# A change to a kernel

A Trainium2 kernel in Tile. Each change is traced through the code before it is run; then its result is given, and at the end why.

## The inputs

From the reference program:

~~~python
D_MODEL = 2048
BATCH = 1
SEQ = 256
DEPTH = 2
N_A_LAYERS = (DEPTH + 1) // 2
N_B_LAYERS = DEPTH - N_A_LAYERS
RET_HEADS = 8
RET_DK = D_MODEL // RET_HEADS
RET_DV = 2 * RET_DK
RET_VDIM = RET_HEADS * RET_DV
RET_CHUNK = 128
ROPE_BASE = 10000.0
GN_EPS = 1e-5
ATT_HEADS = 16
ATT_DH = D_MODEL // ATT_HEADS
MOBA_BLOCK = 256
MOBA_TOPK = 3
MOBA_QCHUNK = 16
REL_BUCKETS = 32
REL_MAX_DIST = 1024
D_FF = 4 * D_MODEL
PLE_DIM = 256
RMS_EPS = 1e-6
NEG_INF = -1e30
kernel_name = "yoco_retention_moba_hybrid"
_drawn_inputs = setup_inputs
def setup_inputs(seed: int = 0) -> dict:
    key = jax.random.key(seed)
    ks = jax.random.split(key, 20)
    f32 = jnp.float32
    def normal(k, shape, fan_in):
        return jax.random.normal(k, shape, f32) * (fan_in ** -0.5)
    def gain(k, shape):
        return 1.0 + 0.02 * jax.random.normal(k, shape, f32)
    ret_cols = 2 * D_MODEL + 2 * RET_VDIM
    return {
        "x": jax.random.normal(ks[0], (BATCH, SEQ, D_MODEL), f32),
        "p": jax.random.normal(ks[1], (DEPTH, BATCH, SEQ, PLE_DIM), f32),
        "ret_norm_g": gain(ks[2], (N_A_LAYERS, D_MODEL)),
        "ret_w_in": normal(ks[3], (N_A_LAYERS, D_MODEL, ret_cols), D_MODEL),
        "ret_w_out": normal(ks[4], (N_A_LAYERS, RET_VDIM, D_MODEL), RET_VDIM),
        "kv_norm_g": gain(ks[5], (D_MODEL,)),
        "w_kv": normal(ks[6], (D_MODEL, 2 * D_MODEL), D_MODEL),
        "att_norm_g": gain(ks[7], (N_B_LAYERS, D_MODEL)),
        "att_w_q": normal(ks[8], (N_B_LAYERS, D_MODEL, D_MODEL), D_MODEL),
        "att_w_o": normal(ks[9], (N_B_LAYERS, D_MODEL, D_MODEL), D_MODEL),
        "rel_bias": 0.5 * jax.random.normal(ks[10], (REL_BUCKETS, ATT_HEADS), f32),
        "mlp_norm_g": gain(ks[11], (DEPTH, D_MODEL)),
        "mlp_w_up": normal(ks[12], (DEPTH, D_MODEL, D_FF), D_MODEL),
        "mlp_w_down": normal(ks[13], (DEPTH, D_FF, D_MODEL), D_FF),
        "ple_norm_g": gain(ks[14], (DEPTH, D_MODEL)),
        "ple_w_up": normal(ks[15], (DEPTH, PLE_DIM, D_MODEL), PLE_DIM),
        "ple_w_gate": normal(ks[16], (DEPTH, D_MODEL, D_MODEL), D_MODEL),
        "final_norm_g": gain(ks[17], (D_MODEL,)),
    }
def setup_inputs(seed=0):
    import zlib
    import numpy as np
    out = dict(_drawn_inputs(seed))
    spreads = {}
    factors = {'kv_norm_g': 8.0,
     'att_norm_g': 8.0,
     'mlp_norm_g': 2.77,
     'ple_norm_g': 42.32,
     'final_norm_g': 8.08}
    for name, (base, spread) in spreads.items():
        noise = np.random.default_rng([zlib.crc32(name.encode()), seed]).standard_normal(out[name].shape)
        drawn = base * np.exp(spread * noise) if base else spread * noise
        out[name] = __import__('jax').numpy.asarray(drawn.astype(out[name].dtype))
    for name, factor in factors.items():
        out[name] = (out[name] * factor).astype(out[name].dtype)
    return out
~~~

## The kernel

This version passes the check below. Parts that the changes do not touch are left out, as marked.

~~~python
import math
from itertools import zip_longest
import numpy as np
import concourse.bacc as bacc
import concourse.bass as bass
import concourse.tile as tile
from concourse import mybir
from concourse.bass_utils import run_bass_kernel_spmd
F32 = mybir.dt.float32
F32R = mybir.dt.float32r
I32 = mybir.dt.int32
AF = mybir.ActivationFunctionType
ALU = mybir.AluOpType
AX = mybir.AxisListType
P = 128
S = 256
D = 2048
KD = D // P
DEPTH = 2
RH, RDK, RDV = 8, 256, 512
RV = RH * RDV
AH, DH = 16, 128
GH = 4
FF = 4 * D
FH = FF // 2
PD = 256
RMS_EPS = 1e-6
GN_EPS = 1e-5
NEG = -1e30
UC = 1024
LEAD = 4
LOOK = 4
SOON = 3
HOLD = 4
WARM = 9
FILL = 5
BR = 32
UPLEAD = 6
FAST = (3, 5, 7, 9, 11, 13)
MLP_ORDER = range(16)
RET_FAST = range(10, 16)
RET_ORDER = (0, 1, 2, 10, 3, 11, 4, 12, 5, 13, 6, 14, 7, 15, 8, 9)
RAWS = 3
RING = 3
G_RET, G_MLP0, G_PLE0, G_KV, G_ATT, G_MLP1, G_PLE1, G_FIN = range(8)
def order_a(tiles, per, lead):
    out = [(n, u) for u in range(per) for n in range(lead)]
    return out + [(n, u) for n in range(lead, tiles) for u in range(per)]
def pack(units):
    u = units.reshape(-1, 2, P, UC).transpose(0, 2, 1, 3)
    return u
def cut_a(w, lead):
    k, n = w.shape
    per, tiles = k // UC, n // P
    u = w.reshape(per, 8, P, tiles, P).transpose(3, 0, 2, 1, 4)
    u = u.reshape(tiles, per, P, UC)
    return np.stack([u[a, b] for a, b in order_a(tiles, per, lead)])
def cut_b(w):
    k, n = w.shape
    u = w.reshape(k // 256, 2, P, n // 512, 512).transpose(3, 0, 2, 1, 4)
    return u.reshape(-1, P, UC)
def cut_s(w):
    u = w.reshape(-1, 2, P, 2, 512).transpose(0, 1, 3, 2, 4).reshape(-1, 4, P, 512)[:, [0, 3, 2, 1]]
    return u.reshape(-1, 2, 2, P, 512).transpose(0, 1, 3, 2, 4).reshape(-1, P, UC)
def cut_d(w):
    u = w.reshape(4, 4, P, 2, 2, P).transpose(0, 3, 2, 4, 1, 5)
    return u.reshape(-1, P, UC)
class Core:
    def __init__(self, nc, tc, pools, io):
        self.nc, self.tc, self.io = nc, tc, io
        self.cp, self.wp, self.sp, self.pp = pools
        self.units, self.slots, self.tasks = [], [], {}
        self.pairs, self.prep, self.loaded, self.spent = [], [], 0, 0
    def begin(self, src, pair):
        s = {"first": len(self.units), "pair": len(self.pairs)}
        self.pairs.append({"src": src, "pair": pair})
        self.slots.append(s)
        return s
    def unit(self, src, j, mm):
        i = len(self.units)
        if j % 2 == 0:
            self.begin(src, j // 2)
        s = self.slots[-1]
        if i > 1:
            self.prep.append((i - (SOON if i < 12 + SOON else LOOK), lambda: self.narrow(s, j % 2)))
        self.units.append(lambda: mm(s["h"][:, j % 2], s["l"][:, j % 2]))
        return i
    def at(self, i, fn):
        self.tasks.setdefault(i, []).append(fn)
    def load(self, p):
        t = p["raw"] = self.wp.tile([P, 2, UC], F32, name="raw", tag="raw", bufs=RAWS)
        self.nc.sync.dma_start(t, self.io[p["src"]][p["pair"]])
    def loads(self):
        while self.loaded < min(len(self.pairs), self.spent + RAWS):
            self.load(self.pairs[self.loaded])
            self.loaded += 1
    def operand(self, s):
        for n in "hl":
            s[n] = self.wp.tile([P, 2, UC], F32R, name=f"w{n}", tag=f"w{n}", bufs=RING)
    def narrow(self, s, u):
        raw = self.pairs[s["pair"]]["raw"]
        if u == 0:
            self.operand(s)
        self.split(s["h"][:, u], s["l"][:, u], raw[:, u])
        self.spent += u
    def wide(self, s, src, n):
        self.operand(s)
        h, l = (s[x].rearrange("p a b -> p (a b)")[:, :n] for x in "hl")
        self.split(h, l, src.rearrange("p a b -> p (a b)")[:, :n])
    def run(self):
        for fn in self.tasks.pop(-1, []):
            fn()
        self.prep.reverse()
        for i, mm in enumerate(self.units):
            self.loads()
            while self.prep and self.prep[-1][0] <= i:
                self.prep.pop()[1]()
                self.loads()
            mm()
            for fn in self.tasks.pop(i, []):
                fn()
        while self.tasks:
            for fn in self.tasks.pop(min(self.tasks)):
                fn()
    def steps(self, i, gen, each=1):
        if not next(gen, True):
            self.at(i + 1, lambda: self.more(i + 1, gen, each))
    def more(self, i, gen, each):
        for _ in range(each):
            if next(gen, True):
                return
        self.at(i + 1, lambda: self.more(i + 1, gen, each))
    def bank(self, name, tag="mm", bufs=4):
        return self.pp.tile([P, 512], F32, name=name, tag=tag, bufs=bufs)
    def aux(self, name):
        return self.bank(name, "aux", 2)
    def slot(self, name, shape=(P, 512), dt=F32):
        return self.sp.tile(list(shape), dt, name=name, tag="s")
    def small(self, name):
        return self.slot(name, (P, S))
    def mm_a(self, ps, wh, wl, rhs, first, last, turned=False):
        mm = self.nc.tensor.matmul
        cut = [slice(k * P, (k + 1) * P) for k in range(8)]
        for low in (True, False) if turned else (False, True):
            for k, c in enumerate(cut):
                end = last and k == 7 and low != turned
                if low:
                    mm(ps[:, S:], wl[:, c], rhs[k][:, :S], start=False, stop=end)
                else:
                    mm(ps, wh[:, c], rhs[k], start=first and k == 0, stop=end)
    def phase_a(self, name, src, base, tiles, per, lead, rhs, evac):
        banks = {}
        for j, (n, u) in enumerate(order_a(tiles, per, lead)):
            def mm(wh, wl, n=n, u=u):
                if u == 0:
                    banks[n] = self.bank(f"{name}{n}", *(("y", 2) if 4 <= n < lead else ()))
                self.mm_a(banks[n], wh, wl, [rhs(u * 8 + k) for k in range(8)], u == 0, u == per - 1, u % 2 == 1)
            i = self.unit(src, base + j, mm)
            if u == per - 1:
                self.at(i, lambda n=n, i=i: self.steps(i, evac(n, banks.pop(n))))
    def phase_d(self, name, src, rhs, evac):
        banks = {}
        for u in range(4):
            for v in range(2):
                def mm(wh, wl, u=u, v=v):
                    m = self.nc.tensor.matmul
                    for n in (2 * v, 2 * v + 1):
                        if u == 0:
                            banks[n] = self.bank(f"{name}{n}")
                        ps = banks[n]
                        for j in range(4):
                            c, x = slice((4 * (n % 2) + j) * P, (4 * (n % 2) + j + 1) * P), rhs(4 * u + j)
                            m(ps, wh[:, c], x, start=u + j == 0, stop=False)
                            m(ps[:, S:], wl[:, c], x[:, :S], start=False, stop=u == 3 and j == 3)
                            if u + v + n == 0 and j == 1:
                                self.idle(FILL)
                i = self.unit(src, 2 * u + v, mm)
                if u == 3:
                    for n in (2 * v, 2 * v + 1):
                        self.at(i, lambda n=n, i=i: self.steps(i, evac(n, banks.pop(n))))
    def mm_b(self, ps, wh, wl, x, t, j, first, last):
        mm = self.nc.tensor.matmul
        c, a, b = slice(j * 512, (j + 1) * 512), slice(t * P, (t + 1) * P), slice(S + t * P, S + (t + 1) * P)
        mm(ps, x[:, a], wh[:, c], start=first, stop=False)
        mm(ps, x[:, a], wl[:, c], start=False, stop=False)
        mm(ps, x[:, b], wh[:, c], start=False, stop=last)
    def phase_b(self, name, src, base, per, rhs, evac):
        banks = []
        for u in range(per):
            def mm(wh, wl, u=u):
                if u == 0:
                    banks.extend(self.bank(f"{name}{t}_") for t in range(2))
                for j in range(2):
                    for t in range(2):
                        self.mm_b(banks[t], wh, wl, rhs(2 * u + j), t, j, u + j == 0, u == per - 1 and j == 1)
            i = self.unit(src, base + u, mm)
        self.at(i, lambda: evac(banks))
        return i
    def project(self, name, src, base, per, rhs, evac):
        for c in range(KD // 4):
            b = len(self.units)
            self.phase_b(f"{name}{c}_", src, base + c * per, per, rhs, lambda banks, c=c, i=b + per - 1: evac(c, banks, i))
    def split(self, dst_h, dst_l, src):
        self.nc.scalar.copy(dst_h, src)
        self.nc.vector.tensor_sub(dst_l, src, dst_h.bitcast(F32))
    def fold(self, dst, ps):
        self.nc.scalar.copy(dst, ps[:, :S])
        self.nc.vector.tensor_add(dst, dst, ps[:, S:])
    def scaled(self, n, g, src):
        t = self.slot(f"x{g}_{n}", dt=F32R)
        gs = self.g[:, g, n:n + 1]
        self.nc.scalar.activation(t[:, :S], src, AF.Copy, scale=gs)
        self.nc.vector.scalar_tensor_tensor(t[:, S:], src, gs, t[:, :S].bitcast(F32), op0=ALU.mult, op1=ALU.subtract)
        return t
    def scaled2(self, n, g, src):
        out = []
        for b in range(2):
            t = self.slot(f"x{g}_{n + b}", dt=F32R)
            out.append((t, src[:, b * S:(b + 1) * S], self.g[:, g, n + b:n + b + 1]))
        for t, x, gs in out:
            self.nc.scalar.activation(t[:, :S], x, AF.Copy, scale=gs)
        for t, x, gs in out:
            self.nc.vector.scalar_tensor_tensor(t[:, S:], x, gs, t[:, :S].bitcast(F32), op0=ALU.mult, op1=ALU.subtract)
        return [t for t, _, _ in out]
    def square(self, c):
        if c == 0:
            self.ssq = self.cp.tile([P, 2, KD // 4], F32, name="ssq", tag="ssq", bufs=2)
        for t in range(2):
            self.nc.scalar.activation(self.slot("sq"), self.h[c][:, t], AF.Square, accum_out=self.ssq[:, t, c:c + 1])
    def turn(self, c, a):
        ps = self.aux("xt")
        for b in range(2):
            for t in range(2):
                o, f = 2 * b + t, 2 * a + b
                self.nc.tensor.transpose(ps[:, o * P:(o + 1) * P], self.h[c][:, t, f * P:(f + 1) * P], self.ident)
        return ps
    def drip(self, c, when, gain):
        self.square(c)
        for a, i in enumerate(when):
            def first(a=a, i=i):
                ps = self.turn(c, a)
                def second():
                    n = 4 * c + 2 * a
                    self.xx[n], self.xx[n + 1] = self.scaled2(n, gain, ps)
                self.at(i + 1, second)
            self.at(i, first)
    def finish(self, c, i, gains):
        self.square(c)
        st = {}
        def turn():
            for a in range(2):
                st[a] = self.turn(c, a)
        def split(f, g, xs):
            n, b = 4 * c + f, f % 2
            xs[n] = self.scaled(n, g, st[f // 2][:, b * S:(b + 1) * S])
# ... lines 256 to 260 left out
    def rsqrt(self, dst, src, eps, n, scale=1.0):
        v = self.nc.vector
        a = self.cp.tile([P, n], F32, name="rs_a", tag="rs_a", bufs=2)
        y = self.cp.tile([P, n], F32, name="rs_y", tag="rs_y", bufs=2)
        w = self.cp.tile([P, n], F32, name="rs_w", tag="rs_w", bufs=2)
        v.tensor_scalar(a, src, scale, eps, op0=ALU.mult, op1=ALU.add)
        v.tensor_single_scalar(y.bitcast(I32), a.bitcast(I32), 1, ALU.logical_shift_right)
        v.tensor_scalar(y.bitcast(I32), y.bitcast(I32), -1, 0x5F3759DF, op0=ALU.mult, op1=ALU.add)
        for c in (3.0, 12.0, 768.0):
            v.tensor_mul(w, y, y)
            v.tensor_mul(w, w, a)
            v.scalar_tensor_tensor(y, w, c, y, op0=ALU.subtract, op1=ALU.mult)
        if dst is None:
            return y
        v.tensor_scalar_mul(dst, y, -1.0 / 8192.0)
    def stats_a(self):
        m = self.cp.tile([P, 2], F32, name="ms", tag="ms", bufs=2)
        self.nc.vector.reduce_sum(m, self.ssq, axis=AX.X)
        self.nc.vector.tensor_scalar_mul(m, m, 1.0 / D)
        self.rn = self.cp.tile([P, 2], F32, name="rn", tag="rn", bufs=2)
        self.rsqrt(self.rn, m, RMS_EPS, 2)
    def spread(self, r):
        ps = self.aux("rb")
        for t in range(2):
            self.nc.tensor.matmul(ps[:, t * P:(t + 1) * P], r[:, t:t + 1].to_broadcast([P, P]), self.ident, start=True, stop=True)
        rb = self.cp.tile([P, S], F32, name="rb", tag="rb", bufs=1)
        self.nc.scalar.copy(rb, ps[:, :S])
        return rb
    def stats_b(self):
        self.rb = self.spread(self.rn)
    def start(self):
        nc, cp, io = self.nc, self.cp, self.io
        self.g = cp.tile([P, 8, KD], F32, name="g")
        nc.scalar.dma_start(self.g, io["gains"])
        warm = cp.tile([P, 2], F32, name="warm")
        nc.vector.memset(warm, 0.0)
        nc.scalar.activation(warm, warm, AF.Silu)
        self.warm(WARM)
        self.h = [cp.tile([P, 2, 512], F32, name=f"h{c}") for c in range(KD // 4)]
        self.xt = [self.slot("xt", (P, 2, S)) for _ in range(KD // 2)]
        raw = self.wp.tile([P, 2, UC], F32, name="raw0", tag="raw", bufs=RAWS)
        first = io["ret_in"][0]
        dma = nc.sync.dma_start
        def load_x(q):
            dma(self.xt[q], io["xt"][:, 2 * q:2 * q + 2])
# ... lines 306 to 313 left out
        raw2 = self.pairs[1]["raw"] = self.wp.tile([P, 2, UC], F32, name="raw2", tag="raw", bufs=RAWS)
# ... lines 315 to 322 left out
        self.ident = cp.tile([P, P], F32, name="ident")
# ... lines 324 to 326 left out
        self.xx = {}
# ... lines 328 to 343 left out
    def warm(self, n):
        self.zero = self.slot("zero", dt=F32R)
        self.nc.vector.memset(self.zero.bitcast(F32), 0.0)
        self.idle(n)
    def idle(self, n):
        ps = self.bank("warm", "y", 2)
        for _ in range(n):
            self.nc.tensor.matmul(ps, self.zero[:, :P], self.zero, start=True, stop=True)
    def start_x(self, n):
        self.xx[n] = self.scaled(n, G_RET, self.xt[n // 2][:, n % 2])
    def load_h(self, c):
        self.nc.sync.dma_start(self.h[c], self.io["xn"][:, :, c * 512:(c + 1) * 512])
    def rot_tables(self):
        r = self.rb[:, None, :].to_broadcast([P, 2, S])
        self.nc.vector.tensor_mul(self.cs, self.cs, r)
    def rotate(self, raw, name):
        v = self.nc.vector
        t1, t2 = self.slot(name + "c", (P, 2, S)), self.slot(name + "s", (P, 2, S))
# ... lines 362 to 373 left out
    def retention(self):
        nc = self.nc
        mm = nc.tensor.matmul
        x, ot = {}, {}
        first = len(self.units)
# ... lines 379 to 386 left out
        for hd in range(RH):
            b, st = len(self.units), {}
            def dec(st=st, hd=hd):
                st["dec"] = self.slot("dec", (P, 384))
                nc.sync.dma_start(st["dec"], self.io["decay"][hd])
            self.at(b, dec)
            def evac_qk(n, ps, st=st, hd=hd):
                nm = "qk"[n // 2]
                if n % 2 == 0:
                    st[nm + "r"] = self.slot(nm + "r", (P, 2, S))
                self.fold(st[nm + "r"][:, n % 2], ps)
                yield
                if n % 2:
                    for _ in range(0 if hd else 8):
                        yield
                    st[nm] = self.rotate(st.pop(nm + "r"), nm)
# ... lines 403 to 425 left out
            def evac_v(banks, st=st):
                st["v"] = self.natural(banks, self.rn)
            self.phase_b(f"v{hd}_", "ret_in", hd * 24 + 8, KD // 2, lambda k: self.xx[k], evac_v)
            def values(st=st):
# ... lines 430 to 439 left out
                mv = self.cp.tile([P, 2, 2], F32, name="mv", tag="mv", bufs=2)
                for t in range(2):
                    bs = self.cp.tile([P, 6], F32, name="bs", tag="bs", bufs=2)
                    nc.vector.bn_stats(bs, ys[t])
                    nc.vector.bn_aggr(mv[:, t], bs)
                r = self.cp.tile([P, 2], F32, name="gr", tag="gr", bufs=2)
# ... lines 446 to 452 left out
            def evac_g(banks, st=st):
                for t in range(2):
                    gs = self.slot("gs")
                    nc.scalar.activation(gs, banks[t], AF.Silu, scale=self.rn[:, t:t + 1])
                    nc.vector.tensor_mul(gs, gs, st["y"][t])
                    st["y"][t] = gs
            self.phase_b(f"g{hd}_", "ret_in", hd * 24 + 16, KD // 2, lambda k: self.xx[k], evac_g)
            def turn(q, c, st=st):
                ps = self.aux("tr")
                for a in range(2):
                    for t in range(2):
                        nc.tensor.transpose(ps[:, (2 * a + t) * P:(2 * a + t + 1) * P], st["y"][t][:, (c + a) * P:(c + a + 1) * P], self.ident)
                yield
                if q in RET_FAST:
                    z = self.slot("z")
                    nc.scalar.copy(z, ps)
                    ps = z
                    yield
                parts = [self.block(x, ot, 2 * q, ps[:, :S], q in RET_FAST), self.block(x, ot, 2 * q + 1, ps[:, S:], False)]
                if q in RET_FAST:
                    parts.append(self.combine(x, q, ps))
                yield from self.both(parts)
            for c in range(2):
                self.at(b + 25 + c, lambda c=c, q=2 * hd + c, i=b + 25 + c, turn=turn: self.steps(i, turn(q, 2 * c)))
        for g in range(2):
            self.sweep(f"ret_out{g}_", "ret_out", g * RV // 256, RET_ORDER, RET_FAST, x, g, ((1, 2), (3, 4)) if g else ((3, 4), (5, 6)), G_MLP0)
    def add(self, gains):
        def evac(c, banks, i):
            for t in range(2):
                self.nc.vector.tensor_add(self.h[c][:, t], self.h[c][:, t], banks[t])
            self.finish(c, i, gains)
        return evac
    def natural(self, banks, r):
        hi, lo = [], []
        for t in range(2):
            a, b = self.slot("vh", dt=F32R), self.slot("vl", dt=F32R)
            sc = r[:, t:t + 1]
            self.nc.scalar.activation(a, banks[t], AF.Copy, scale=sc)
            self.nc.vector.scalar_tensor_tensor(b, banks[t], sc, a.bitcast(F32), op0=ALU.mult, op1=ALU.subtract)
            hi.append(a)
            lo.append(b)
        return hi, lo
    def both(self, gens):
        for _ in zip_longest(*gens):
            yield
    def block(self, x, st, k, src, half):
        if half:
            if st.get("c") is None:
                st["c"] = self.slot("ac", (P, 4, P), F32R)
                h, l = st["c"][:, 0], st["c"][:, 1]
            else:
                h, l = st["c"][:, 2], st["c"][:, 3]
                st["c"] = None
            src = src[:, :P]
            x[k, 0] = h, l
        else:
            z = self.slot("a", dt=F32R)
            h, l = z[:, :S], z[:, S:]
            for t in range(2):
                x[k, t] = z[:, t * P:(t + 1) * P], z[:, S + t * P:S + (t + 1) * P]
        self.nc.scalar.copy(h, src)
        yield
        self.nc.vector.tensor_sub(l, src, h.bitcast(F32))
        yield
    def combine(self, x, q, src):
        v = self.nc.vector
        z = src.rearrange("p (b c) -> p b c", b=4)
        f = self.slot("sf", (P, 4, P))
        v.tensor_sub(f[:, 0:2], z[:, 0::3], z[:, 1:2].to_broadcast([P, 2, P]))
        v.tensor_add(f[:, 2], f[:, 1], z[:, 0])
        v.tensor_sub(f[:, 3], z[:, 2], f[:, 2])
        yield
        h, l = self.slot("sh", dt=F32R), self.slot("sl", dt=F32R)
        f = f.rearrange("p a b -> p (a b)")
        self.nc.scalar.copy(h, f)
        yield
        self.nc.vector.tensor_sub(l, f, h.bitcast(F32))
        for n, name in enumerate(("S3", "S1", "S2", "S4")):
            x[q, name] = h[:, n * P:(n + 1) * P], l[:, n * P:(n + 1) * P]
        yield
    def sweep(self, name, src, first, order, fast, x, g, when, gain, rows=None):
        banks, left = {}, {}
        tags = {"P1": "y", "P5": "y", "Q6": "aux", "Q7": "aux"}
        def add(s, ops):
            for bank, _, _ in ops:
                left[bank] = left.get(bank, 0) + 1
            def mm():
                h, l = (s[n].rearrange("p a (b c) -> p (a b) c", b=2) for n in "hl")
                m = self.nc.tensor.matmul
                for bank, which, j in ops:
                    start = bank not in banks
                    if start:
                        banks[bank] = self.bank(f"{name}{bank}_", *((tags[bank], 2) if bank in tags else ()))
                    left[bank] -= 1
                    ps, (xh, xl) = banks[bank], x[which]
                    m(ps, xh, h[:, j], start=start, stop=False)
                    m(ps, xh, l[:, j], start=False, stop=False)
                    m(ps, xl, h[:, j], start=False, stop=left[bank] == 0)
            self.units.append(mm)
            return len(self.units) - 1
        for n, q in enumerate(order):
            a, b, due = 2 * q, 2 * q + 1, self.slots[-1 if n else -2]["first"]
            s = self.begin(src, first + q)
            if q in fast:
                add(s, [("C01", (q, "S4"), 1), ("C00", (b, 0), 2), ("P1", (a, 0), 0)])
                t = {"first": len(self.units), "pair": s["pair"]}
                self.slots.append(t)
                e = add(t, [("P5", (q, "S1"), 0), ("Q6", (q, "S2"), 1), ("C10", (b, 1), 2), ("Q7", (q, "S3"), 3)])
                self.prep.append((due, lambda s=s, t=t: self.sums(s, t)))
                self.prep.append((due, lambda s=s: self.corner(s)))
                self.prep.append((s["first"], lambda t=t: self.wide(t, t["t"], 2 * UC)))
            else:
                for r in range(2):
                    i = add(s, [(f"C{r}{c}", (k, r), j) for c, ks in ((0, ((a, 0), (b, 2))), (1, ((a, 3), (b, 1)))) for k, j in ks])
                self.prep.append((due, lambda s=s: self.whole(s)))
        last = when is not None and g == 1
        self.at(i - 1, lambda: self.collect(banks, g, 0, rows))
        self.at(i, lambda: self.collect(banks, g, 1, rows))
        for fn, u in zip(self.shared(banks, g, rows), (e + 1, e + 2) + ((i, i) if last else (i + 1, i + 2))):
            self.at(u, fn)
        if when is not None:
            def end():
                for c in range(2):
                    self.drip(2 * g + c, [i + k for k in when[c]], gain)
            self.at(i if last else i + 2, end)
    def accumulate(self, h, src, t, rows, sign=1):
        v = self.nc.vector
        if rows:
            c = t if sign > 0 else 2 + t
            v.scalar_tensor_tensor(h, src, rows["r2"][:, c:c + 1], h, op0=ALU.mult, op1=ALU.add)
        else:
            (v.tensor_add if sign > 0 else v.tensor_sub)(h, h, src)
    def collect(self, banks, g, t, rows):
        for c in range(2):
            self.accumulate(self.h[2 * g + c][:, t], banks[f"C{t}{c}"], t, rows)
    def shared(self, banks, g, rows):
        v = self.nc.vector
        z = {}
        def into(t, c, src, sign=1):
            self.accumulate(self.h[2 * g + c][:, t], src, t, rows, sign)
        def one():
            z["q"], z["u"] = self.slot("q"), self.slot("u")
            self.nc.scalar.copy(z["q"], banks["P1"])
            into(0, 0, z["q"])
        def two():
            v.tensor_sub(z["q"], z["q"], banks["Q6"])
            v.tensor_add(z["u"], z["q"], banks["P5"])
            into(0, 1, z["u"], -1)
        def three():
            v.tensor_add(z["q"], z["q"], banks["Q7"])
            into(1, 0, z["q"])
        def four():
            v.tensor_add(z["q"], z["q"], banks["P5"])
            into(1, 1, z["q"], -1)
        return [one, two, three, four]
    def whole(self, s):
        self.wide(s, self.pairs[s["pair"]]["raw"], 2 * UC)
        self.spent += 1
    def corner(self, s):
        self.wide(s, self.pairs[s["pair"]]["raw"], 3 * UC // 2)
        self.spent += 1
    def sums(self, s, t):
        v = self.nc.vector
        t["t"] = self.wp.tile([P, 2, UC], F32, name="tsum", tag="tsum")
        r, o = (z.rearrange("p a (b c) -> p (a b) c", b=2) for z in (self.pairs[s["pair"]]["raw"], t["t"]))
        v.tensor_add(o[:, 0::3], r[:, 0:2], r[:, 3:4].to_broadcast([P, 2, 512]))
        v.tensor_add(o[:, 1], o[:, 0], r[:, 1])
        v.tensor_add(o[:, 2], o[:, 1], r[:, 2])
    def mlp(self, layer, gains):
        nc = self.nc
        v = nc.vector
        st = {}
        b = len(self.units)
        def rows():
            st["r2"] = self.cp.tile([P, 4], F32, name="r2", tag="r2", bufs=2)
            v.tensor_mul(st["r2"][:, :2], self.rn, self.rn)
            v.tensor_scalar_mul(st["r2"][:, 2:], st["r2"][:, :2], -1.0)
        self.at(b + 4, self.stats_a)
        self.at(b + 6, rows)
        x, pair = {}, {}
        for half in range(2):
            def evac_up(n, ps, half=half):
                q = n // 2
                if n % 2 == 0:
                    pair[q] = self.slot("t", (P, 2, S))
                t = pair[q][:, n % 2]
                self.fold(t, ps)
                yield
                v.scalar_tensor_tensor(t, t, 0.0, t, op0=ALU.max, op1=ALU.mult)
                parts = []
                if n % 2:
                    z = pair.pop(q)
                    if q in FAST:
                        parts.append(self.combine(x, q, z.rearrange("p a b -> p (a b)")))
                        next(parts[0])
                yield
                yield from self.both([self.block(x, st, n, t, q in FAST and n % 2 == 0)] + parts)
            self.phase_a(f"up{half}_", f"mlp_up{layer}", half * 64, 32, 2, 1 if half else UPLEAD, lambda k: self.xx[k], evac_up)
            for g in range(2):
                when = (((2, 3), (5, 7)) if g else ((3, 4), (5, 6))) if half else None
                self.sweep(f"dn{half}{g}_", f"mlp_dn{layer}", (half * 2 + g) * FH // 256, MLP_ORDER, FAST, x, g, when, gains[0], st)
    def ple(self, layer, gains):
        nc = self.nc
        b = len(self.units)
        st = {"up": {}}
        def hold():
            self.xx = {}
        self.at(b + 2, lambda: st.update(x=self.xx))
        self.at(b + 11, hold)
        def load_p():
            st["p"] = self.slot("p", (P, 2, S))
            nc.sync.dma_start(st["p"], self.io["pt"][layer])
        def split_p():
            st["ph"], st["pl"] = self.slot("ph", (P, 2, S), F32R), self.slot("pl", (P, 2, S), F32R)
            self.split(st["ph"], st["pl"], st.pop("p"))
        self.at(b - 10, load_p)
        self.at(b - 6, split_p)
        for c in range(4):
            def mm(wh, wl, c=c):
                for t in range(2):
                    ps = self.bank(f"pu{c}_{t}")
                    for j in range(2):
                        x = st["ph"][:, j, t * P:(t + 1) * P], st["pl"][:, j, t * P:(t + 1) * P]
                        w = wh[:, j * 512:(j + 1) * 512], wl[:, j * 512:(j + 1) * 512]
                        for n, (a, b) in enumerate(((0, 0), (0, 1), (1, 0))):
                            nc.tensor.matmul(ps, x[a], w[b], start=j + n == 0, stop=j == 1 and n == 2)
                    st["up"][c, t] = self.slot(f"pu{c}_{t}")
                    nc.scalar.copy(st["up"][c, t], ps)
            self.unit(f"ple_up{layer}", c, mm)
        self.at(b + 4, self.stats_a)
        def evac(c, banks, i):
            rn = self.rn
            def gate(t):
                s = self.slot("gt")
                nc.scalar.activation(s, banks[t], AF.Sigmoid, scale=rn[:, t:t + 1])
                nc.vector.tensor_mul(s, s, st["up"][c, t])
                nc.vector.tensor_add(self.h[c][:, t], self.h[c][:, t], s)
            def rest():
                gate(1)
                self.finish(c, i + 1, gains)
            gate(0)
            self.at(i + 1, rest)
        if gains != [G_FIN]:
            self.project(f"gt{layer}_", f"ple_gate{layer}", 0, KD // 2, lambda k: st["x"][k], evac)
            return
        self.last(st, f"ple_gate{layer}")
    def last(self, st, src):
        nc = self.nc
        per, hold = KD // 2, HOLD
        b = len(self.units)
        fin = {"ssq": {}}
        def gains():
            for c in range(4):
                fin["g", c] = self.slot(f"gf{c}")
                row = self.io["gfin"]
                nc.sync.dma_start(fin["g", c], bass.AP(tensor=row.tensor, offset=row.offset + c * 512, ap=[[0, P], [1, 512]]))
        self.at(b, gains)
        def flip():
            for c in range(4):
                nc.vector.tensor_scalar_mul(fin["g", c], fin["g", c], -1.0 / 8192.0)
        self.at(b + 4, flip)
        def gate(c, t, bank, cuts=1):
# ... lines 715 to 717 left out
            if c == 0:
                fin["ssq"][t] = self.cp.tile([P, 4 + t], F32, name=f"fssq{t}")
# ... lines 720 to 724 left out
                nc.vector.tensor_mul(s[:, p], s[:, p], st["up"][c, t][:, p])
                nc.vector.tensor_add(h[:, p], h[:, p], s[:, p])
                nc.scalar.activation(self.slot("sq")[:, p], h[:, p], AF.Square, accum_out=fin["ssq"][t][:, c + i:c + i + 1])
            if cuts == 1:
                nc.vector.tensor_mul(h, h, fin["g", c])
        def evac(c, banks, i):
            if c == 0:
                fin["rn"] = self.rn
            for t in range(2):
                gate(c, t, banks[t])
        for c in range(3):
            self.phase_b(f"gl{c}_", src, c * per, per, lambda k: st["x"][k], lambda banks, c=c: evac(c, banks, 0))
        banks, held = [], []
        def mm(wh, wl, u):
            if u == 0:
                banks.extend(self.bank(f"gl3_{t}_") for t in range(2))
            held.append((u, wh, wl))
            if per - hold <= u < per - 1:
                return
            for t in range(2):
                for v, h, l in held:
                    for j in range(2):
                        self.mm_b(banks[t], h, l, st["x"][2 * v + j], t, j, v + j == 0, v == per - 1 and j == 1)
                if u == per - 1:
                    if t:
                        gate(3, 1, banks[1], 2)
                        for c in (0, 2, 3):
                            scale(0, c)
                        norm(1)
                        for c in (0, 1, 3, 2):
                            scale(1, c)
                    else:
                        gate(3, 0, banks[0])
                        norm(0)
            held.clear()
        def norm(t):
            m = self.cp.tile([P, 1], F32, name=f"fm{t}")
            nc.vector.reduce_sum(m, fin["ssq"][t], axis=AX.X)
            fin["r", t] = self.rsqrt(None, m, RMS_EPS, 1, 1.0 / D)
        def scale(t, c):
            r = fin["r", t]
            h = self.h[c][:, t]
            if (t, c) == (1, 3):
                nc.vector.scalar_tensor_tensor(h, h, r, fin["g", c], op0=ALU.mult, op1=ALU.mult)
            elif c == 0:
                nc.vector.tensor_scalar_mul(h, h, r)
            else:
                nc.scalar.activation(h, h, AF.Copy, scale=r)
            q = nc.scalar if (t, c) == (1, 2) else nc.sync
            q.dma_start(self.io["out"][t * P:(t + 1) * P, c * 512:(c + 1) * 512], h)
        for u in range(per):
            self.unit(src, 3 * per + u, lambda wh, wl, u=u: mm(wh, wl, u))
    def bias_rows(self, i):
        nc, cp, io = self.nc, self.cp, self.io
        st = {}
        def load():
            st["rb"] = cp.tile([33, AH], F32, name="relb")
            nc.vector.memset(st["rb"][32:33], NEG)
            nc.sync.dma_start(st["rb"][:32], io["rel_bias"])
            st["oh"] = self.slot("oh", (33, 384))
            nc.sync.dma_start(st["oh"], io["onehot"])
        def rows():
            ps = self.aux("bv")
            nc.tensor.matmul(ps[:AH, :384], st["rb"], st["oh"], start=True, stop=True)
            st["bv"] = self.slot("bv", (AH, 384))
            nc.vector.tensor_copy(st["bv"], ps[:AH, :384])
        def store():
            nc.scalar.dma_start(io["bvec"], st["bv"][:, None, :].to_broadcast([AH, BR, 384]))
# ... lines 793 to 795 left out
    def attention(self):
        nc = self.nc
        mm = nc.tensor.matmul
        first = len(self.units)
# ... lines 800 to 802 left out
        def q_scale():
            sc["s"] = self.cp.tile([P, 2], F32, name="qs")
            nc.vector.tensor_scalar_mul(sc["s"], self.rn, DH ** -0.5)
        self.at(first + 8, q_scale)
        self.ot = {}
        for g in range(AH // GH):
            b, st = len(self.units), {}
            def table(st=st, g=g):
                st["T"] = []
                bv = self.io["bvec"]
                for j in range(0, GH, 2):
                    t = self.slot("T", (P, 2, S))
                    for q in range(0, P, BR):
                        src = bass.AP(tensor=bv.tensor, offset=bv.offset + (g * GH + j) * BR * 384 + 127 - q, ap=[[383, BR], [BR * 384, 2], [1, S]])
                        nc.sync.dma_start(t[q:q + BR], src)
                    st["T"] += [t[:, 0], t[:, 1]]
            self.at(b, table)
            def evac_k(n, ps, st=st):
                t = self.small("kt")
                self.fold(t, ps)
                yield
                yield
                nc.vector.tensor_mul(t, t, self.rb)
                x = self.slot("kx", dt=F32R)
                self.split(x[:, :S], x[:, S:], t)
                st["k", n] = x
            def evac_q(n, ps, st=st):
                t = self.small("qt")
                self.fold(t, ps)
                yield
                x = self.slot("qx", dt=F32R)
                self.split(x[:, :S], x[:, S:], t)
                st["q", n] = x
            self.phase_a(f"ak{g}_", "att", g * 24, GH, 2, LEAD if g == 0 else 1, lambda k: self.xx[k], evac_k)
            self.phase_a(f"aq{g}_", "att", g * 24 + 8, GH, 2, 1, lambda k: self.x2[k], evac_q)
            def logits(j, st=st):
# ... lines 839 to 848 left out
                mx = self.cp.tile([P, 2], F32, name="mx", tag="mx", bufs=2)
                sm = self.cp.tile([P, 2], F32, name="sm", tag="sm", bufs=2)
# ... lines 851 to 861 left out
            def turn(j, st=st):
                p = st.pop(("p", j))
                ps = self.aux("pt")
                for i, (c, o) in enumerate(((0, 0), (1, 1), (2, 2))):
                    nc.tensor.transpose(ps[:, o * P:(o + 1) * P], p[:, c * P:(c + 1) * P], self.ident)
                st["t", j] = []
                for c in (slice(0, S), slice(S, 384)):
                    n = c.stop - c.start
                    x = self.slot("px", (P, 2 * n), F32R)
                    self.split(x[:, :n], x[:, n:], ps[:, c])
                    st["t", j].append(x)
            def evac_v(banks, st=st):
                st["v"] = self.natural(banks, self.rn)
# ... lines 875 to 894 left out
def program(nc, io):
    with tile.TileContext(nc) as tc, tc.manual_schedule(), \
            tc.tile_pool(name="const", bufs=1) as cp, tc.tile_pool(name="w", bufs=1) as wp, \
            tc.tile_pool(name="slots", bufs=61) as sp, \
            tc.tile_pool(name="psum", bufs=1, space=bass.MemoryType.PSUM) as pp, \
            tc.tile_pool(name="dram", bufs=1, space=bass.MemoryType.DRAM) as dp:
        io["bvec"] = dp.tile([AH, BR, 384], F32, name="bvec")
        c = Core(nc, tc, (cp, wp, sp, pp), io)
        c.at(-1, c.start)
        c.retention()
        c.x2 = {}
        c.bias_rows(len(c.units) + 10)
        c.mlp(0, [G_PLE0])
        c.ple(0, [G_KV, G_ATT])
        c.attention()
        c.mlp(1, [G_PLE1])
        c.ple(1, [G_FIN])
        c.run()
def shape_constants():
    f = np.float32
    half = RDK // 2
# ... lines 916 to 929 left out
def kernel(x, p, ret_norm_g, ret_w_in, ret_w_out, kv_norm_g, w_kv, att_norm_g, att_w_q, att_w_o,
# ... lines 931 to 933 left out
    gains = np.stack([arr(g) for g in (ret_norm_g[0], mlp_norm_g[0], ple_norm_g[0], kv_norm_g, att_norm_g[0],
                                       mlp_norm_g[1], ple_norm_g[1], final_norm_g)])
    w_in, w_kv, w_q = arr(ret_w_in)[0], arr(w_kv), arr(att_w_q)[0]
    parts = []
    for h in range(RH):
        q, k = h * RDK, D + h * RDK
        v, g = 2 * D + h * RDV, 2 * D + RV + h * RDV
        qk = np.concatenate([w_in[:, q:q + RDK], w_in[:, k:k + RDK]], 1)
        parts += [cut_a(qk, 1) if h else cut_d(qk), cut_b(w_in[:, v:v + RDV]), cut_b(w_in[:, g:g + RDV])]
    data = {"ret_in": pack(np.concatenate(parts))}
    parts = []
    for g in range(AH // GH):
        c = slice(g * GH * DH, (g + 1) * GH * DH)
        parts += [cut_a(w_kv[:, :D][:, c], LEAD if g == 0 else 1), cut_a(w_q[:, c], 1), cut_b(w_kv[:, D:][:, c])]
    data["att"] = pack(np.concatenate(parts))
    out = arr(ret_w_out)[0]
    data["ret_out"] = pack(np.concatenate([cut_s(out[:, :1024]), cut_s(out[:, 1024:])]))
    data["att_o"] = pack(cut_b(arr(att_w_o)[0]))
    for i in range(DEPTH):
        up, dn = arr(mlp_w_up)[i], arr(mlp_w_down)[i]
        data[f"mlp_up{i}"] = pack(np.concatenate([cut_a(up[:, :FH], UPLEAD), cut_a(up[:, FH:], 1)]))
        parts = [cut_s(dn[:FH, :1024]), cut_s(dn[:FH, 1024:]), cut_s(dn[FH:, :1024]), cut_s(dn[FH:, 1024:])]
        data[f"mlp_dn{i}"] = pack(np.concatenate(parts))
        data[f"ple_up{i}"] = pack(cut_b(arr(ple_w_up)[i]))
        data[f"ple_gate{i}"] = pack(cut_b(arr(ple_w_gate)[i]))
    data["xt"] = x[0].T.reshape(KD, P, S).transpose(1, 0, 2)
    data["xn"] = x[0].reshape(2, P, D).transpose(1, 0, 2)
    data["gfin"] = arr(final_norm_g)[None]
    data["pt"] = p[:, 0].transpose(0, 2, 1).reshape(DEPTH, 2, P, S).transpose(0, 2, 1, 3)
    data["gains"] = gains.reshape(8, KD, P).transpose(2, 0, 1)
    data["rel_bias"] = rel_bias
    data.update(shape_constants())
    data = {k: np.ascontiguousarray(a) for k, a in data.items()}
    nc = bacc.Bacc("TRN2", target_bir_lowering=False, num_devices=1, dynamic_dma_scratch_size=1024)
    io = {k: nc.dram_tensor(k, a.shape, F32, kind="ExternalInput").ap() for k, a in data.items()}
    io["out"] = nc.dram_tensor("out", (S, D), F32, kind="ExternalOutput").ap()
# ... lines 970 to 973 left out
~~~

## The check

Each version is built for the chip and then run in the instruction-level simulator with its race detector on. The run must end, and the outputs must be finite and agree with the reference within bounds. A version can fail by a data race, a semaphore race, a deadlock, NaN or inf, wrong values, a read of memory that it has not written, or a refusal by the build. The simulator fills memory that was never written with NaN and refuses most reads of bytes that still belong to an earlier tile. Tile gives a tile its slot at its first write; tiles of one tag take their slots in the order in which the code first writes them, while other ready work may be reordered; a deadlock over slots is found when the kernel is built. The race detector takes semaphore waits and drains, with what follows from them, as order. Queue order serves between TensorE's matmuls and transposes, except in the row-tile case below; on another engine it does not order a compute instruction's write after an earlier compute instruction's read, whatever the distance. It also counts as data races, when nothing orders them, two engines on one PSUM bank and 32-partition quadrant, reads included; two matmuls from different row tiles of one tiling mode into one bank and quadrant; and two Pool instructions in which different Q7 cores both read or both write the same 16 partitions, the cores being counted from each operand's start partition. A wait on an engine's compute instruction covers its earlier compute instructions. Most reads of SBUF or PSUM bytes last written under another tensor's name are refused, padding included.

## Change 1, to the kernel above

~~~diff
--- before.py
+++ after.py
@@ -22,7 +22,6 @@
 AH, DH = 16, 128
 GH = 4
 FF = 4 * D
-FH = FF // 2
 PD = 256
 RMS_EPS = 1e-6
 GN_EPS = 1e-5
@@ -36,8 +35,9 @@
 FILL = 5
 BR = 32
 UPLEAD = 6
-FAST = (3, 5, 7, 9, 11, 13)
-MLP_ORDER = range(16)
+PART = 16
+MIX = (0, 1, 2)
+LAST = (3, 4, 6)
 RET_FAST = range(10, 16)
 RET_ORDER = (0, 1, 2, 10, 3, 11, 4, 12, 5, 13, 6, 14, 7, 15, 8, 9)
 RAWS = 3
@@ -76,13 +76,14 @@
         self.pairs.append({"src": src, "pair": pair})
         self.slots.append(s)
         return s
-    def unit(self, src, j, mm):
+    def unit(self, src, j, mm, ahead=None):
         i = len(self.units)
         if j % 2 == 0:
             self.begin(src, j // 2)
         s = self.slots[-1]
         if i > 1:
-            self.prep.append((i - (SOON if i < 12 + SOON else LOOK), lambda: self.narrow(s, j % 2)))
+            due = self.slots[-1 - ahead]["first"] if ahead else i - (SOON if i < 12 + SOON else LOOK)
+            self.prep.append((due, lambda: self.narrow(s, j % 2)))
         self.units.append(lambda: mm(s["h"][:, j % 2], s["l"][:, j % 2]))
         return i
     def at(self, i, fn):
@@ -103,10 +104,17 @@
             self.operand(s)
         self.split(s["h"][:, u], s["l"][:, u], raw[:, u])
         self.spent += u
+    def high(self, s, src, n):
+        self.operand(s)
+        self.nc.scalar.copy(s["h"].rearrange("p a b -> p (a b)")[:, :n], src.rearrange("p a b -> p (a b)")[:, :n])
+    def low(self, s, src, n):
+        h, l, w = (x.rearrange("p a b -> p (a b)")[:, :n] for x in (s["h"], s["l"], src))
+        self.nc.vector.tensor_sub(l, w, h.bitcast(F32))
     def wide(self, s, src, n):
-        self.operand(s)
-        h, l = (s[x].rearrange("p a b -> p (a b)")[:, :n] for x in "hl")
-        self.split(h, l, src.rearrange("p a b -> p (a b)")[:, :n])
+        self.high(s, src, n)
+        self.low(s, src, n)
+    def raw(self, s):
+        return self.pairs[s["pair"]]["raw"]
     def run(self):
         for fn in self.tasks.pop(-1, []):
             fn()
@@ -148,14 +156,14 @@
                     mm(ps[:, S:], wl[:, c], rhs[k][:, :S], start=False, stop=end)
                 else:
                     mm(ps, wh[:, c], rhs[k], start=first and k == 0, stop=end)
-    def phase_a(self, name, src, base, tiles, per, lead, rhs, evac):
+    def phase_a(self, name, src, base, tiles, per, lead, rhs, evac, ahead=None):
         banks = {}
         for j, (n, u) in enumerate(order_a(tiles, per, lead)):
             def mm(wh, wl, n=n, u=u):
                 if u == 0:
                     banks[n] = self.bank(f"{name}{n}", *(("y", 2) if 4 <= n < lead else ()))
                 self.mm_a(banks[n], wh, wl, [rhs(u * 8 + k) for k in range(8)], u == 0, u == per - 1, u % 2 == 1)
-            i = self.unit(src, base + j, mm)
+            i = self.unit(src, base + j, mm, ahead)
             if u == per - 1:
                 self.at(i, lambda n=n, i=i: self.steps(i, evac(n, banks.pop(n))))
     def phase_d(self, name, src, rhs, evac):
@@ -283,7 +291,7 @@
         ps = self.aux("rb")
         for t in range(2):
             self.nc.tensor.matmul(ps[:, t * P:(t + 1) * P], r[:, t:t + 1].to_broadcast([P, P]), self.ident, start=True, stop=True)
-        rb = self.cp.tile([P, S], F32, name="rb", tag="rb", bufs=1)
+        rb = self.slot("rb", (P, S))
         self.nc.scalar.copy(rb, ps[:, :S])
         return rb
     def stats_b(self):
@@ -475,7 +483,8 @@
             for c in range(2):
                 self.at(b + 25 + c, lambda c=c, q=2 * hd + c, i=b + 25 + c, turn=turn: self.steps(i, turn(q, 2 * c)))
         for g in range(2):
-            self.sweep(f"ret_out{g}_", "ret_out", g * RV // 256, RET_ORDER, RET_FAST, x, g, ((1, 2), (3, 4)) if g else ((3, 4), (5, 6)), G_MLP0)
+            for _ in self.sweep(f"ret_out{g}_", "ret_out", g * RV // 256, 0, RET_ORDER, RET_FAST, x, g, ((1, 2), (3, 4)) if g else ((3, 4), (5, 6)), G_MLP0):
+                pass
     def add(self, gains):
         def evac(c, banks, i):
             for t in range(2):
@@ -530,9 +539,11 @@
         for n, name in enumerate(("S3", "S1", "S2", "S4")):
             x[q, name] = h[:, n * P:(n + 1) * P], l[:, n * P:(n + 1) * P]
         yield
-    def sweep(self, name, src, first, order, fast, x, g, when, gain, rows=None):
+    def sweep(self, name, src, first, base, order, fast, x, g, when, gain, rows=None, mixed=False):
         banks, left = {}, {}
         tags = {"P1": "y", "P5": "y", "Q6": "aux", "Q7": "aux"}
+        if mixed:
+            tags["C11"] = "y"
         def add(s, ops):
             for bank, _, _ in ops:
                 left[bank] = left.get(bank, 0) + 1
@@ -551,24 +562,34 @@
             self.units.append(mm)
             return len(self.units) - 1
         for n, q in enumerate(order):
-            a, b, due = 2 * q, 2 * q + 1, self.slots[-1 if n else -2]["first"]
-            s = self.begin(src, first + q)
+            a, b = 2 * q, 2 * q + 1
+            s = self.begin(src, first + q - base)
+            back = [z["first"] for z in self.slots[-3:-1]]
+            due = back[0] if mixed or n == 0 else back[1]
             if q in fast:
                 add(s, [("C01", (q, "S4"), 1), ("C00", (b, 0), 2), ("P1", (a, 0), 0)])
                 t = {"first": len(self.units), "pair": s["pair"]}
                 self.slots.append(t)
                 e = add(t, [("P5", (q, "S1"), 0), ("Q6", (q, "S2"), 1), ("C10", (b, 1), 2), ("Q7", (q, "S3"), 3)])
-                self.prep.append((due, lambda s=s, t=t: self.sums(s, t)))
-                self.prep.append((due, lambda s=s: self.corner(s)))
-                self.prep.append((s["first"], lambda t=t: self.wide(t, t["t"], 2 * UC)))
+                if mixed:
+                    self.prep.append((due, lambda s=s: self.high(s, self.raw(s), 3 * UC // 2)))
+                    self.prep.append((due, lambda s=s, t=t: self.sums(s, t)))
+                    self.prep.append((back[1], lambda s=s: self.corner(s, False)))
+                    self.prep.append((back[1], lambda t=t: self.wide(t, t["t"], 2 * UC)))
+                else:
+                    self.prep.append((due, lambda s=s, t=t: self.sums(s, t)))
+                    self.prep.append((due, lambda s=s: self.corner(s)))
+                    self.prep.append((s["first"], lambda t=t: self.wide(t, t["t"], 2 * UC)))
             else:
                 for r in range(2):
                     i = add(s, [(f"C{r}{c}", (k, r), j) for c, ks in ((0, ((a, 0), (b, 2))), (1, ((a, 3), (b, 1)))) for k, j in ks])
                 self.prep.append((due, lambda s=s: self.whole(s)))
+            yield
         last = when is not None and g == 1
-        self.at(i - 1, lambda: self.collect(banks, g, 0, rows))
+        self.at(i if mixed else i - 1, lambda: self.collect(banks, g, 0, rows))
         self.at(i, lambda: self.collect(banks, g, 1, rows))
-        for fn, u in zip(self.shared(banks, g, rows), (e + 1, e + 2) + ((i, i) if last else (i + 1, i + 2))):
+        late = (e + 3, e + 4) if mixed else (i, i) if last else (i + 1, i + 2)
+        for fn, u in zip(self.shared(banks, g, rows), (e + 1, e + 2) + late):
             self.at(u, fn)
         if when is not None:
             def end():
@@ -608,8 +629,10 @@
     def whole(self, s):
         self.wide(s, self.pairs[s["pair"]]["raw"], 2 * UC)
         self.spent += 1
-    def corner(self, s):
-        self.wide(s, self.pairs[s["pair"]]["raw"], 3 * UC // 2)
+    def corner(self, s, both=True):
+        if both:
+            self.high(s, self.raw(s), 3 * UC // 2)
+        self.low(s, self.raw(s), 3 * UC // 2)
         self.spent += 1
     def sums(self, s, t):
         v = self.nc.vector
@@ -630,27 +653,39 @@
         self.at(b + 4, self.stats_a)
         self.at(b + 6, rows)
         x, pair = {}, {}
-        for half in range(2):
-            def evac_up(n, ps, half=half):
-                q = n // 2
-                if n % 2 == 0:
-                    pair[q] = self.slot("t", (P, 2, S))
-                t = pair[q][:, n % 2]
-                self.fold(t, ps)
-                yield
-                v.scalar_tensor_tensor(t, t, 0.0, t, op0=ALU.max, op1=ALU.mult)
-                parts = []
-                if n % 2:
-                    z = pair.pop(q)
-                    if q in FAST:
-                        parts.append(self.combine(x, q, z.rearrange("p a b -> p (a b)")))
-                        next(parts[0])
-                yield
-                yield from self.both([self.block(x, st, n, t, q in FAST and n % 2 == 0)] + parts)
-            self.phase_a(f"up{half}_", f"mlp_up{layer}", half * 64, 32, 2, 1 if half else UPLEAD, lambda k: self.xx[k], evac_up)
+        tiles, blocks = FF // P, FF // 256
+        fast = [q for q in range(blocks) if q % (PART // 2) in (MIX if q < blocks - PART // 2 else LAST)]
+        def evac_up(n, ps):
+            q = n // 2
+            if n % 2 == 0:
+                pair[q] = self.slot("t", (P, 2, S))
+            t = pair[q][:, n % 2]
+            self.fold(t, ps)
+            yield
+            nc.scalar.activation(t, t, AF.Relu)
+            nc.scalar.activation(t, t, AF.Square)
+            gens = [self.block(x, st, n, t, q in fast and n % 2 == 0)]
+            if n % 2:
+                z = pair.pop(q)
+                if q in fast:
+                    gens.append(self.combine(x, q, z.rearrange("p a b -> p (a b)")))
+            yield from self.both(gens)
+        up, dn = f"mlp_up{layer}", f"mlp_dn{layer}"
+        def x_up(k):
+            return self.xx[k]
+        self.phase_a("up0_", up, 0, PART, 2, UPLEAD, x_up, evac_up)
+        for part in range(tiles // PART):
+            last = part == tiles // PART - 1
+            b = part * PART // 2
             for g in range(2):
-                when = (((2, 3), (5, 7)) if g else ((3, 4), (5, 6))) if half else None
-                self.sweep(f"dn{half}{g}_", f"mlp_dn{layer}", (half * 2 + g) * FH // 256, MLP_ORDER, FAST, x, g, when, gains[0], st)
+                when = (((2, 3), (5, 7)) if g else ((3, 4), (5, 6))) if last else None
+                sw = self.sweep(f"dn{part}{g}_", dn, (part * 2 + g) * PART // 2, b, range(b, b + PART // 2), fast, x, g, when, gains[0], st, not last)
+                for p in range(PART // 2):
+                    if not last:
+                        n = (part + 1) * PART + g * PART // 2 + p
+                        self.phase_a(f"up{n}_", up, 2 * n, 1, 2, 1, x_up, lambda _, ps, n=n: evac_up(n, ps), 2)
+                    next(sw)
+                next(sw, None)
     def ple(self, layer, gains):
         nc = self.nc
         b = len(self.units)
@@ -951,8 +986,8 @@
     data["att_o"] = pack(cut_b(arr(att_w_o)[0]))
     for i in range(DEPTH):
         up, dn = arr(mlp_w_up)[i], arr(mlp_w_down)[i]
-        data[f"mlp_up{i}"] = pack(np.concatenate([cut_a(up[:, :FH], UPLEAD), cut_a(up[:, FH:], 1)]))
-        parts = [cut_s(dn[:FH, :1024]), cut_s(dn[:FH, 1024:]), cut_s(dn[FH:, :1024]), cut_s(dn[FH:, 1024:])]
+        data[f"mlp_up{i}"] = pack(np.concatenate([cut_a(up[:, :PART * P], UPLEAD), cut_a(up[:, PART * P:], 1)]))
+        parts = [cut_s(dn[k:k + PART * P, c:c + 1024]) for k in range(0, FF, PART * P) for c in (0, 1024)]
         data[f"mlp_dn{i}"] = pack(np.concatenate(parts))
         data[f"ple_up{i}"] = pack(cut_b(arr(ple_w_up)[i]))
         data[f"ple_gate{i}"] = pack(cut_b(arr(ple_w_gate)[i]))
~~~

### Trace

1. The diff, in order.
- `FH`, `FAST` and `MLP_ORDER` go; `PART = 16`, `MIX`, `LAST` arrive.
- `unit` gains `ahead`, which sets the prep due unit (tags wh, wl, raw).
- `wide` is cut into `high` and `low`; `raw()` is added.
- `phase_a` passes `ahead` on.
- `rb` moves from its own const tag to pool tag `s`.
- `sweep` becomes a generator with `base` and `mixed`; C11 gets tag `y`; dues and evacuation units change. Retention drains it with a loop.
- `corner` can skip its high part.
- `mlp` runs four parts of 16 up tiles, interleaving up with down. `evac_up` uses Relu then Square on ScalarE.
- The host cuts `mlp_up` and `mlp_dn` to match.

2. Weight indexing. `up0_` takes 32 units, indices 0..31, matching `cut_a(up[:, :2048], 6)`. The rest has lead 1, so tile n, half u sits at 32+2(n-16)+u = 2n+u, and the call passes base `2 * n`. With `n = (part + 1) * PART + g * PART // 2 + p`, parts 0..2 cover 16..63 once. Each `cut_s` piece is 2048x1024, hence 8 pairs; `first + q - base` gives (2·part+g)·8 + 0..7, up to 63. Host order is k outer, c inner, the same. Indices agree.

3. Are activations ready? `evac_up` on unit i folds, at i+1 does Relu, Square and the first step of block and combine, at i+2 the second, at i+3 sets `x[q, "S*"]`. Part 0 reads q 0..7 from tiles 0..15. Tile 15 ends at unit 31, and q=7 runs after seven further steps. Tile 63 ends just before the step of q=23, while q=31 comes a whole sweep start later. Tile 17 (q=8) is made at part 0, p=1. For the odd tile of a lead pair, combine is emitted at i+1, where i is the odd tile's unit; the even tile's Relu and Square were emitted at that same i. Every read follows its write. Relu then Square equals max(x,0)·x.

4. Prep order: `run` pops only the head, so could a later due block an earlier need? Take slots tp, U, s, t, U', s'. Dues: high(s) and sums at tp; low(s) and wide(t) at U; narrow U' twice at `slots[-3]` = s; high(s') at t. These never decrease. For non-fast steps: s at the previous s, U' at U, s' at s. Entry from `up0_` (end L): last narrow due L-5, first U due L-4, then s due L-2. Exit to the last part: `back[0]` is the last U, after q23's due of q22's first unit. Nothing is blocked.

5. Ring of 3 for wh and wl. At tp.first the live ones are tp, U, s; at U.first: U, s, t; at s.first: s, t, U'; at t.first: t, U', s'. Non-fast gives U, s, U' and then s, U', s'. Delaying low(s) keeps the wl first writes in order s, t, U', since nothing else writes wl between. Into ple: q30's t at i-2, q31 at i-1 and i. The first ple narrow has due i-3 but follows q31's whole at i-2; live are t30, s31, ple. Three suffice at each place.

6. raw and tsum. `spent` rises in `corner` only after high, sums and low have read raw, so no load takes its slot early. At high(s') U' is already spent, hence s' lies inside `spent + RAWS`. `tsum` has one buffer: sums writes it, wide(t) reads it at U.first, and the next sums is emitted at t.first, later. `3 * UC // 2` = 1536 covers blocks 0..2, all that the first unit's matmuls read.

7. PSUM tag `mm`, 4 banks. Mixed: C01, C00, C10 and one up bank, exactly 4. The up bank is folded in the task of its last unit. Both `collect` calls run at unit i, before the next sweep's first up unit. In the last part C11 is back in `mm` and no up bank is open: 4 again.

8. Tag `y`, 2 banks, now P1, P5, C11: is there a deadlock? Fast q are 0,1,2 of each part; e is the second unit of q2. `one` reads P1 at e+1. Units e+1, e+2 are up; q3 takes e+3, e+4, and C11 is first written at e+4, in P1's bank. P5 is last read in `four` at e+4. The next sweep's P1 takes P5's bank, and its P5 takes C11's, collected at i. Up banks with n of 4 and 5 in `up0_` are folded before q0. It closes.

9. Tag `aux`, 2 banks. Mixed Q6 and Q7 end at e+2 and e+3. Last part, g=0: e = i-2, so `two` is at i and `three` at i+1. `drip` opens xt at i+3..i+6 and its last reader is at i+7. The g=1 sweep has q24..26 on i+1..i+6, q27's first unit at i+7 and its second, opening Q6 and Q7, at i+8. Tasks at i+7 precede unit i+8, so the banks are free. For g=1, `two`, `three`, `four` and `end` share unit i in that append order, so `square` sees the finished h.

10. Start and stop. `left` is filled while building and consumed in `run`, after all generators are drained. Each accumulator has its own bank, so a start clears no neighbour, in line with what the Trainium skill says of zero regions on its PSUM page. q%8 = 7 is never fast, so `i` names the last block's second unit.

11. Pool `s`, 61 slots. A fast q holds 3.5 tiles, others 2: 3·3.5+5·2 = 20.5 per part. At the g=0/g=1 turn: 20.5 + half the next part (12.5) + 16 for `xx` = 49, plus a few short-lived tiles such as t. The old halves needed 6·3.5+10·2 = 41, plus 16. Lower now. There are 12 fast blocks, so `st["c"]` ends as None.

12. `rb` in `s`: const space shrinks by 1 KiB and the pool does not grow. In retention its printed reader is `rot_tables`; in attention it lives through `evac_k` of every group, one more slot next to `xx`, `x2`, kx, qx, T, v. The attention lines are partly left out, so that peak cannot be formed; no printed line shows an overrun.

13. Moved reads. `xx` is rewritten only by the last part's `drip`, after all up matmuls. `st["r2"]` is set at b+6, before the first collect. Retention dues: n=0 uses old slots[-2], otherwise slots[-1], as before the change. Relu and Square in place on SBUF are legal for ScalarE.

14. Weighing: no fault was found. The riskiest new access is C11 in tag `y`, closed by `one` at e+1 ahead of unit e+4; the residual risk is the extra `s` slot for `rb` in attention. The forecast is a pass.

Verdict before the run: it passes the check (chance of passing: 83 in 100).

### Result

The version passed the check.

## Why change 1 passed

A near version deadlocked:

~~~text
DeadlockException: Deadlock detected!
Tile xt_11148 (needed by I-11149, InstMatmult from kernel.py::243) is waiting for a slot of tag 'aux' of pool 'psum' (bufs=2); all of that tag's slots are held by dn31_Q6__11137, dn31_Q7__11144.
If the tiles on a line above must be live at the same time, raise bufs= for their tag or give some of them another tag.
  line 1005, in kernel: program(nc, io)
  line 931, in program: with tile.TileContext(nc) as tc, tc.manual_schedule(), \
~~~

From that version to this one:

~~~diff
--- before.py
+++ after.py
@@ -38,5 +38,5 @@
 PART = 16
 MIX = (0, 1, 2)
-LAST = (1, 3, 5)
+LAST = (3, 4, 6)
 RET_FAST = range(10, 16)
 RET_ORDER = (0, 1, 2, 10, 3, 11, 4, 12, 5, 13, 6, 14, 7, 15, 8, 9)
~~~

The tight place is tag `aux`, two banks, in the last part. With `i` the last unit of the g=0 sweep, `drip` opens `xt` banks in the tasks of i+3 to i+6. The g=1 sweep already runs there, two units per block: q24 at i+1, q25 at i+3, q26 at i+5, q27 at i+7.

`LAST = (3, 4, 6)` makes q27 its first fast block. Q6 and Q7 open in unit i+8, after the last `xt` is read at i+7.

`LAST = (1, 3, 5)` makes q25 fast, so unit i+4 opens both. The i+3 `xt` can be released by `second` on other engines. The `xt` turned in the task of i+4 then finds both banks held by `dn31_Q6__11137` and `dn31_Q7__11144`, exactly the pair named. Those sums still need matmuls of q27 and q29, and are read by `two` at e+2 and `three` at that sweep's end. On TensorE these matmuls come after the waiting transpose, so neither bank can be freed. That it is the i+4 `xt` is likely, as the message gives no unit.

The rule comes from the message and the code: an accumulator keeps its slot until its last reader, and here no `aux` tile may be asked of TensorE in between. Tile found this while building, so nothing reached a chip.

The trace in hindsight. The forecast was right. Step 9 decided it: it set `drip` at i+3..i+6 with a last reader at i+7 against Q6 and Q7 opening at i+8, the margin that the near version removes. Recounted, no step fails in its conclusion; step 8 says that the fast q are 0, 1, 2 of each part, which holds only for the three mixed parts, since the last uses `LAST`.

Step 14 ranked C11 in tag `y` as the riskiest access and left `aux` out, although the near run shows `aux` breaking on one constant. Step 12 rested partly on left-out attention lines: the peak of the 61 slots with `rb` moved into `s` was not formed. The pass settles that doubt for the build, together with the ring, `mm` and `y` counts of steps 5, 7 and 8.

To carry over. When a change moves which blocks of a sweep open long-lived accumulators, place their first-write and last-read units beside every other user of the same PSUM tag, including work that the previous sweep scheduled past its end.
